# A change to a kernel

A Trainium2 kernel in Tile for eight cores. Each change is traced through the code before it is run; then its result is given, and at the end why.

## The inputs

From the reference program:

~~~python
D_MODEL = 1024
BATCH = 1
SEQ = 512
DEPTH = 2
GRID_W = 64
CTX_LEN = 256
ROPE_BASE = 10000.0
EPS = 1e-6
NEG = -1e30
N_MOD = 9
D_GROUP = D_MODEL // 4
MLA_HEADS = 4
MLA_NOPE = 64
MLA_ROPE = 32
MLA_V = 64
MLA_Q_RANK = 192
MLA_KV_RANK = 128
SC_WIDTH = D_GROUP
SC_K = 3
WA_HEADS = 4
WA_KV_HEADS = 2
WA_HEAD_DIM = 64
WINDOW = 128
BLOCK = 128
CF_WIDTH = D_GROUP
CF_K = 31
D_FF = 2816
IN_SIZES = (MLA_Q_RANK, MLA_KV_RANK, MLA_ROPE, 3 * SC_WIDTH,
            WA_HEADS * WA_HEAD_DIM, 2 * WA_KV_HEADS * WA_HEAD_DIM, 2 * CF_WIDTH)
D_IN = sum(IN_SIZES)
D_MIX = MLA_HEADS * MLA_V + SC_WIDTH + WA_HEADS * WA_HEAD_DIM + CF_WIDTH
kernel_name = "hybrid_parallel_group_dit_block"
_drawn_inputs = setup_float32
def setup_float32(seed: int = 0) -> dict:
    key = jax.random.key(0)
    ks = iter(jax.random.split(key, 40))
    f32 = jnp.float32
    def nrm(shape, scale):
        return jax.random.normal(next(ks), shape, f32) * scale
    def gain(shape):
        return 1.0 + 0.05 * jax.random.normal(next(ks), shape, f32)
    L, D = DEPTH, D_MODEL
    return {
        "x": nrm((BATCH, SEQ, D), 1.0),
        "c": nrm((BATCH, D), 1.0),
        "ctx": nrm((BATCH, CTX_LEN, D), 1.0),
        "c_ctx": nrm((D,), 1.0),
        "w_mod": nrm((L, D, N_MOD * D), D ** -0.5),
        "b_mod": nrm((L, N_MOD * D), 0.02),
        "g_ffn1": gain((L, D)),
        "w1_gate": nrm((L, D, D_FF), D ** -0.5),
        "w1_up": nrm((L, D, D_FF), D ** -0.5),
        "w1_down": nrm((L, D_FF, D), D_FF ** -0.5),
        "g_mix": gain((L, D)),
        "w_in": nrm((L, D, D_IN), D ** -0.5),
        "g_mla_q": gain((L, MLA_Q_RANK)),
        "w_mla_uq": nrm((L, MLA_Q_RANK, MLA_HEADS * (MLA_NOPE + MLA_ROPE)), MLA_Q_RANK ** -0.5),
        "g_mla_kv": gain((L, MLA_KV_RANK)),
        "w_mla_ukv": nrm((L, MLA_KV_RANK, MLA_HEADS * (MLA_NOPE + MLA_V)), MLA_KV_RANK ** -0.5),
        "w_sc_conv": nrm((L, SC_K, SC_WIDTH), SC_K ** -0.5),
        "wa_sink": nrm((L, WA_HEADS), 0.5),
        "w_cf_conv": nrm((L, CF_K, CF_WIDTH), CF_K ** -0.5),
        "b_cf_conv": nrm((L, CF_WIDTH), 0.02),
        "g_cf_ln": gain((L, CF_WIDTH)),
        "b_cf_ln": nrm((L, CF_WIDTH), 0.02),
        "w_out": nrm((L, D_MIX, D), D_MIX ** -0.5),
        "g_ffn2": gain((L, D)),
        "w2_gate": nrm((L, D, D_FF), D ** -0.5),
        "w2_up": nrm((L, D, D_FF), D ** -0.5),
        "w2_down": nrm((L, D_FF, D), D_FF ** -0.5),
        "g_final": gain((D,)),
    }
def setup_float32(seed=0):
    import zlib
    import numpy as np
    out = dict(_drawn_inputs(seed))
    spreads = {}
    factors = {'g_mla_q': 8.0,
     'g_mla_kv': 7.487,
     'wa_sink': 64.0,
     'b_cf_conv': 8.0,
     'g_cf_ln': 4.287,
     'b_cf_ln': 8.0}
    for name, (base, spread) in spreads.items():
        noise = np.random.default_rng([zlib.crc32(name.encode()), seed]).standard_normal(out[name].shape)
        drawn = base * np.exp(spread * noise) if base else spread * noise
        out[name] = __import__('jax').numpy.asarray(drawn.astype(out[name].dtype))
    for name, factor in factors.items():
        out[name] = (out[name] * factor).astype(out[name].dtype)
    return out
def setup_inputs():
    return {k: jnp.asarray(v).astype(jnp.bfloat16) for k, v in setup_float32(0).items()}
~~~

## The kernel

This version passes the check below. Parts that the changes do not touch are left out, as marked.

~~~python
import ml_dtypes
import numpy as np
import concourse.bass as bass
from concourse import mybir
F32 = mybir.dt.float32
BF = mybir.dt.bfloat16
F16 = mybir.dt.float16
I32 = mybir.dt.int32
AF = mybir.ActivationFunctionType
OP = mybir.AluOpType
AX = mybir.AxisListType
SH8 = ("core_a", "core_b", "hbm")
GROUP = [list(range(8))]
P = 128
# ... lines 15 to 24 left out
def _rope(d, npart):
    inv = 10000.0 ** (-np.arange(0, d // 2, 2, dtype=np.float32) / np.float32(d // 2))
    nf = d // 4
    cos = np.zeros((8, npart, 64), np.float32)
    sin = np.zeros((8, npart, 64), np.float32)
    perm = np.zeros((P, P), np.float32)
    for p in range(npart):
# ... lines 32 to 36 left out
        for r in range(8):
            pos = np.full(64, r, np.float32) if e < d // 2 else np.arange(64, dtype=np.float32)
            a = (pos * f).astype(np.float32)
            cos[r, p] = np.cos(a)
            sin[r, p] = np.sin(a) * (-1.0 if first else 1.0)
# ... lines 42 to 45 left out
        self.W = 5 * n
class Half:
    def __init__(self, name, v, h, ex, rc, part):
        self.name, self.v, self.h, self.ex, self.rc, self.part = name, v, h, ex, rc, part
class Coro:
    def __init__(self, prio, gen):
# ... lines 52 to 64 stand in the diff
        c = Coro(prio, gen)
        c.eng, c.need = eng, need
        self.fired.append((c, 0.0))
    def settle(self, end):
        for what, delay in self.fired:
            if isinstance(what, Coro):
                what.ready = end
                self.live.append(what)
            else:
                self.events[what] = end + delay
        del self.fired[:]
    def run(self):
        self.settle(0.0)
        del self.steps[:]
        while self.live:
            cand = []
            for c in self.live:
                if all(w in self.events for w in c.waits) and self.banks + c.need <= 7:
                    ready = max([c.ready, self.clock[c.eng]] + [self.events[w] for w in c.waits])
                    cand.append((ready, c))
# ... lines 85 to 91 stand in the diff
            del self.steps[:]
            try:
                y = next(c.gen)
                y = y if isinstance(y, tuple) else (y,)
                c.eng, lat, c.waits = y + (0.0, ())[len(y) - 1:]
                c.need = 0
                if c.eng[-1].isdigit():
                    c.need, c.eng = int(c.eng[-1]), c.eng[0]
            except StopIteration:
# ... lines 101 to 114 stand in the diff
    def __getattr__(self, name):
        fn, key, model = getattr(self.eng, name), self.key, self.model
        def call(out, *a, **k):
            src = a[0] if a and hasattr(a[0], "shape") else out
            n = int(np.prod((src if name.startswith("reduce") or name == "tensor_reduce" else out).shape[1:]))
            if key == "S":
                dur = 0.07 + n * 0.00083 + (0.1 if "bias" in k else 0.0)
            elif key == "G":
                dur = 0.1 + n * 0.0024
            else:
                dur = 0.07 + n * 0.00104
            model.cost(key, dur)
            return fn(out, *a, **k)
        return call
def kernel(tc, ins, outs):
    nc = tc.nc
    T = nc.tensor
    model = Model()
    V, S, G = (Timed(e, k, model) for e, k in ((nc.vector, "V"), (nc.scalar, "S"), (nc.gpsimd, "G")))
    fire, spawn = model.fire, model.spawn
# ... lines 135 to 137 left out
    tabs_np = np.stack([cM, sM, cW, sW], axis=2).reshape(8 * P, 4 * 64)
    mask_np = np.zeros((8, 2, P, 512), np.float32)
    kp = np.arange(512)
    for r in range(8):
        for hf in range(2):
            for row in range(P):
                q = r * 64 + hf * 32 + row % 32
                mask_np[r, hf, row] = np.where(np.abs(kp - q) <= 128, 0.0, -1e30)
    tabs_d = nc.inline_tensor(tabs_np, name="rope_tabs")
    mask_d = nc.inline_tensor(mask_np.transpose(0, 2, 1, 3).reshape(8 * P, 1024).astype(bf), name="win_mask")
    cst_np = np.zeros((P, 6, P), np.float32)
    cst_np[:, 0] = np.eye(P)
# ... lines 150 to 154 left out
    L = Stream("L", 64, 0)
    C = Stream("C", 32, 1)
    with tc.sbuf_pool(name="const", bufs=1) as cp, tc.sbuf_pool(name="wts", bufs=1) as wp, \
# ... lines 158 to 160 left out
        def ps(dt=F32):
            model.banks += 1
            return pp.tile([P, 512 if dt == F32 else 1024], dt, tag="ps", name="ps")
        def sb(shape, dt, tag, bufs=2):
            return kp_.tile(shape, dt, tag=tag, name=tag, bufs=bufs)
        latest = [None]
        ORDER = mybir.DependencyInfo(mybir.DependencyClass.NoSync, mybir.DependencyReason.SCHED_ONLY)
        def mm(out, lhsT, rhs, start, stop):
            latest[0] = T.matmul(out, lhsT, rhs, start=start, stop=stop, skip_group_check=True).ins.name
            model.cost("T", max(0.0266, int(np.prod(rhs.shape[1:])) * 0.000513))
        def warm(k):
            for _ in range(k):
                T.matmul(scratch[:, 0:256], identb, cstf[:, 0:256], start=True, stop=True, skip_group_check=True)
        model.warm = warm
        def tr(out, in_, ident):
            T.transpose(out, in_, ident)
            model.cost("T", 0.066)
        def rel(n=1):
            model.banks -= n
        pid_sp = nc.sync.partition_id()
# ... lines 181 to 186 left out
        cst = cp.tile([P, 6, P], BF, name="cst")
        cstf = cst[:].rearrange("p a b -> p (a b)")
        identb = cst[:, 0, :]
        ones = cst[:, 1, :]
        ones64 = cst[:, 2, :]
        xt = {}
        for st, src in ((L, "x"), (C, "ctx")):
            t = sb([P, 2, 8, 64], F16, "vc_L" if st is L else "vt_L", 1)[:].rearrange("p a b c -> p (a b c)").bitcast(BF)
            xt[st.name] = t
        nc.sync.dma_start(out=xt["L"][:64, 0:1024], in_=ins["x"][0, :, :])
        nc.scalar.dma_start(out=cstf[:, 0:2 * P], in_=cst_d[:, 0:2 * P])
        last = []
# ... lines 199 to 204 stand in the diff
        def sdma(out, in_, **kw):
            tc.add_manual_dep(nc.sync.dma_start(out=out, in_=in_, **kw).ins, last[-1].name, ORDER)
        sent = []
        def exchange(stream, out, src, **how):
            with tc.collective(replica_groups=GROUP, shared_outs=[out], sems=1, stream=stream) as cc:
                (rv,) = cc.sems
                inc = cc.remote_dma_broadcast_einops(out, src, remote_sem=rv, **how)
                cc.wait_inc(rv, inc, acquire=[out])
            if sent:
                tc.add_manual_dep(cc.last_trigger.ins, sent[-1].name, ORDER)
# ... lines 215 to 225 stand in the diff
        def load_va(l, e):
            ra = cp.tile([96, P], BF, name=f"ra{l}")
            e(out=ra[0:72, :], in_=ins["b_mod"][l].rearrange("(a p) -> a p", p=P))
            for k, nm in enumerate(("g_ffn1", "g_mix", "g_ffn2")):
                e(out=ra[72 + 8 * k:80 + 8 * k, :], in_=ins[nm][l].rearrange("(a p) -> a p", p=P))
            raw["a", l] = ra
        def load_vb(l, e):
            rb = cp.tile([85, P], BF, name=f"rb{l}")
            G.memset(rb[:], 0.0)
            e(out=rb[0:62, :], in_=ins["w_cf_conv"][l].rearrange("k (t p) -> (k t) p", p=P))
            e(out=rb[62:68, :], in_=ins["w_sc_conv"][l].rearrange("k (t p) -> (k t) p", p=P))
            for k, nm in enumerate(("b_cf_conv", "g_cf_ln", "b_cf_ln")):
                e(out=rb[68 + 2 * k:70 + 2 * k, :], in_=ins[nm][l].rearrange("(t p) -> t p", p=P))
            e(out=rb[74:75, :], in_=ins["g_mla_kv"][l:l + 1, :])
            e(out=rb[75:76, :], in_=ins["g_mla_q"][l:l + 1, 0:128])
            e(out=rb[76:77, 0:64], in_=ins["g_mla_q"][l:l + 1, 128:192])
            if l == 1:
                e(out=rb[77:85, :], in_=ins["g_final"].rearrange("(a p) -> a p", p=P))
            raw["b", l] = rb
        def make_vec(k, l):
            n = 96 if k == "a" else 85
            pt = ps(dt=BF)
            tr(pt[:, 0:n], raw[k, l][:, :], identb[0:n, 0:n])
            v = cp.tile([P, n], F32, name=f"v{k}{l}")
            V.tensor_copy(v[:], pt[:, 0:n])
            rel()
            (vA if k == "a" else vB)[l] = v
        load_va(0, nc.gpsimd.dma_start)
# ... lines 254 to 259 left out
        ident16 = cp.tile([P, P], F16, name="ident16")
        perm16 = cp.tile([P, 2, P], F16, name="perm16")
        tabs = cp.tile([P, 4, 64], F32, name="tabs")
        mask = cp.tile([P, 2, 512], BF, name="mask")
        def sigmoid(out, x):
            m = out.shape[0]
            S.activation(out, x, AF.Relu, bias=k44[0:m])
            S.activation(out, out, AF.Exp, scale=-1.0)
            S.activation(out, out, AF.Ln, scale=float(np.exp(np.float32(44.0))), bias=kone[0:m])
            S.activation(out, out, AF.Exp, scale=-1.0)
        def rsqrt(src, w, scale, tag):
            a = sb([P, w], F32, tag, 1)[:]
            S.activation(a, src, AF.Ln, scale=scale, bias=keps[:])
# ... lines 273 to 281 left out
        def mod_mm(l, a, b):
            k = b - a
            pm = ps()
            for i in range(k):
                mm(pm[:, 4 * i:4 * i + 4], big[:, (a + i) * P:(a + i + 1) * P], cs16[:], True, True)
            v = pm[:, 0:4 * k].rearrange("p (a b) -> p a b", b=4)
            lo = sb([P, 24, 2], F32, "modlo", 1)
            S.copy(lo[:, 0:k, :], v[:, :, 2:4])
            mine = sb([P, 24, 2], F32, "modmine", 2)
# ... lines 291 to 298 stand in the diff
            base = a // 8
            red = sb([P, 24, 2], F32, "modred", 1)
            V.tensor_reduce(red[:].rearrange("p a b -> p (a b)"), every[:].rearrange("p r f -> p f r"), AX.X, OP.add)
            V.tensor_tensor(mods[l][:, a:b, :], red[:], vA[l][:, a:b].unsqueeze(2).to_broadcast([P, k, 2]), OP.add)
            A = cp.tile([P, 8, 2], F32, name=f"A{l}_{base}")
# ... lines 304 to 307 left out
            if base != 3:
                Gx = cp.tile([P, 8, 2], F32, name=f"G{l}_{base}")
# ... lines 310 to 312 left out
            fire("mod", l, base, delay=0.8)
# ... lines 314 to 316 left out
        ffw, mixw = {}, {}
        def load_gu(l, w):
            wg = wp.tile([P, 8, 352], BF, tag="wg", name="wg", bufs=2)
            wu = wp.tile([P, 8, 352], BF, tag="wu", name="wu", bufs=2)
            for t, nm in ((wg, "gate"), (wu, "up")):
                src = ins[f"w{w}_{nm}"][l].rearrange("(c p) f -> p c f", p=P)
# ... lines 323 to 336 stand in the diff
            for b in ((1184, 1248), (1248, 1184)):
                wdma(out=wi[:, :, b[0]:b[0] + 64], in_=src[:, :, b[1]:b[1] + 64])
# ... lines 339 to 345 stand in the diff
            wdma(out=wuq[:, 0, :], in_=ins["w_mla_uq"][l, 0:128, :])
            wdma(out=wuq[0:64, 1, :], in_=ins["w_mla_uq"][l, 128:192, :])
            wukv = wp.tile([P, 512], BF, tag="wukv", name="wukv", bufs=1)
            wdma(out=wukv[:], in_=ins["w_mla_ukv"][l])
            sink = wp.tile([P, 1], BF, tag="sink", name="sink", bufs=1)
# ... lines 351 to 357 stand in the diff
            wdma(out=wo[:, 2:4, :], in_=w[256:512].rearrange("(c p) f -> p c f", p=P))
            wdma(out=wo[:, 6:8, :], in_=w[768:1024].rearrange("(c p) f -> p c f", p=P))
            wdma(out=wo[:, 0:2, :], in_=w[0:256].rearrange("(c p) f -> p c f", p=P))
            for kv in range(2):
# ... lines 362 to 367 stand in the diff
            V.tensor_copy(wkr[:].rearrange("p c (a b) -> p c a b", a=4),
                          wi[:, :, 320:352].unsqueeze(2).to_broadcast([P, 8, 4, 32]))
            mixw[l]["wkr"] = wkr
            fire("wi", l)
        def prep_abs(l):
            m = mixw[l]
            wuq, wukv = m["wuq"], m["wukv"]
            sinkf = wp.tile([P, 1], F32, tag="sinkf", name="sinkf", bufs=1)
            V.tensor_copy(sinkf[:], m["sinkb"][:])
            wvc = wp.tile([P, 4, 64], BF, tag="wvc", name="wvc", bufs=1)
            V.tensor_copy(wvc[:], wukv[:].rearrange("p (h s d) -> p h s d", h=4, s=2)[:, :, 1, :])
            wqT = wp.tile([64, 4, 256], BF, tag="wqT", name="wqT", bufs=1)
            wkT = wp.tile([64, 4, P], BF, tag="wkT", name="wkT", bufs=1)
            pt = ps(dt=BF)
            for h in range(4):
                for k in range(2):
                    tr(pt[0:64, h * 256 + k * P:h * 256 + (k + 1) * P], wuq[:, k, h * 96:h * 96 + 64], identb)
            S.copy(wqT[:], pt[0:64, 0:1024].rearrange("p (h r) -> p h r", h=4))
            pt = ps(dt=BF)
            for h in range(4):
                tr(pt[0:64, h * P:(h + 1) * P], wukv[:, h * P:h * P + 64], identb)
            S.copy(wkT[:], pt[0:64, 0:512].rearrange("p (h r) -> p h r", h=4))
            rel(2)
            yield "T1"
            wab = wp.tile([P, 2, 2, 4, P], F16, tag="wab", name="wab", bufs=1)
            wqr = wp.tile([P, 2, 4, 32], F16, tag="wqr", name="wqr", bufs=1)
            for k in range(2):
                gq = vB[l][:, 75 + k:76 + k]
                pa = ps()
                for h in range(4):
                    mm(pa[:, h * P:(h + 1) * P], wqT[:, h, k * P:(k + 1) * P], wkT[:, h, :], True, True)
                pav = pa[:, :].rearrange("p (h c) -> p h c", h=4)
                S.activation(wab[:, 0, k], pav, AF.Copy, scale=gq)
                V.scalar_tensor_tensor(wab[:, 1, k], pav, gq, wab[:, 0, k], OP.mult, OP.subtract)
                V.tensor_scalar(wqr[:, k], wuq[:, k, :].rearrange("p (h e) -> p h e", h=4)[:, :, 64:96], gq, None, OP.mult)
                rel()
# ... lines 404 to 410 stand in the diff
                g = G.tensor_tensor(dg[:, k:k + 2, :], identb.unsqueeze(1).to_broadcast([P, 2, P]),
                                vB[l][:, k:k + 2].unsqueeze(2).to_broadcast([P, 2, P]), OP.mult)
                tc.add_manual_dep(g.ins, latest[0], ORDER)
                yield "G"
            fire("dg", l)
# ... lines 416 to 419 left out
        L.h = cp.tile([P, 8, 64], F32, name="h_L")
        C.h = cp.tile([P, 8, 32], F32, name="h_C")
        L.gath = rcL[:, 0:8 * L.W].rearrange("p (r f) -> p r f", r=8)
        C.gath = rcC[:, :, 0:C.W]
        for st in (L, C):
            st.edge = cp.tile([P, 10, 64], F16, name="edge_" + st.name)
            G.memset(st.edge[:, 0, :], 0.0)
            G.memset(st.edge[:, 9, :], 0.0)
# ... lines 428 to 434 left out
        for i in range(2):
            part = cp.tile([P, 8, 8, 32], F16, name=f"part_L{i}")
            halves.append(Half(f"L{i}", 0, L.h[:, :, 32 * i:32 * i + 32],
                               exL[:, 2048 * i:2048 * i + 2048].rearrange("p (r f) -> p r f", r=8),
                               rcL[:, 2048 * i:2048 * i + 2048].rearrange("p (r f) -> p r f", r=8), part[:]))
        part = cp.tile([P, 8, 8, 32], F16, name="part_C")
        HC = Half("C", 1, C.h[:], exC[:], rcC[:], part[:])
        def load_h(st):
            pt = ps(dt=BF)
            for c in range(8):
                tr(pt[:, c * st.n:(c + 1) * st.n], xt[st.name][: st.n, c * P:(c + 1) * P], identb[: st.n, : st.n])
# ... lines 446 to 461 left out
        def normed(hs, A, *key):
            t = []
            def pre():
                t.append(times(hs.h, A, hs.name))
                fire("hA", hs.name, *key)
                return
                yield
            spawn(hs.prio, pre(), "V")
            r = yield from norm_r(hs.h, 32, hs.name)
            yield "V", 0.0, (("hA", hs.name) + key,)
            return t[0], r.unsqueeze(1).to_broadcast([P, 8, 32])
        def pre_mix(hs, st, hf, l):
            yield "S", 0.0, (("mod", l, 3),)
            q = slice(32 * hf, 32 * hf + 32)
            A, B, _ = coef(l, 3, hs.v)
            t, r = yield from normed(hs, A, l, 3)
            V.tensor_tensor(t, t, r, OP.mult)
            V.tensor_tensor(st.yh[:, :, q], t, B.to_broadcast([P, 8, 32]), OP.add)
            fire("yh", hs.name, l)
# ... lines 481 to 483 left out
            fire("yl", hs.name, l)
        def resid(h, src, Gv, tag):
            V.tensor_tensor(h, h, src if Gv is None else times(src, Gv, tag), OP.add)
        def ffn(st, l, w):
            base = 0 if w == 1 else 6
            prio = st.prio
            y = sb([P, 8, 32], F16, "y_" + st.name, 1)
            if (l, w) == (0, 1):
                yield "S"
                r = yield from norm_r(st.h, 32, st.name)
                yield "V"
                t = times(st.h, r.unsqueeze(1), st.name)
                yield "V", 0.0, (("mod", l, base),)
                A, B, Gv = coef(l, base, st.v)
                V.tensor_tensor(t, t, A.to_broadcast([P, 8, 32]), OP.mult)
            else:
                yield "S", 0.0, (("mod", l, base),)
                A, B, Gv = coef(l, base, st.v)
# ... lines 502 to 509 stand in the diff
            def post(f, fm, pg, pu):
                t = sb([P, 256], F32, "fa", 4)[0:fm]
                sigmoid(t, pg[0:fm, 0:256])
# ... lines 513 to 516 left out
                V.tensor_tensor(hid[0:fm, f, :], t, pu[0][0:fm, 0:256], OP.mult)
                rel()
                fire("hid", f, *key)
            for f in range(3):
                fm = FT[f]
                pg = ps()
                for c in range(8):
                    mm(pg[0:fm, 0:256].rearrange("p (r t) -> p r t", t=32), wg[:, c, f * P:f * P + fm],
                       st.ex[:, :, c * 32:(c + 1) * 32], c == 0, c == 7)
                pu = []
                spawn(prio, post(f, fm, pg, pu), "S")
                yield "T1"
                pu.append(ps())
                for c in range(8):
                    mm(pu[0][0:fm, 0:256].rearrange("p (r t) -> p r t", t=32), wu[:, c, f * P:f * P + fm],
                       st.ex[:, :, c * 32:(c + 1) * 32], c == 0, c == 7)
                fire("u", f, *key)
                yield "T1", 0.0, ((("d", l, w), ("hid", 0) + key, ("hid", 1) + key, ("hid", 2) + key) if f == 2 else ())
            wd = ffw[l, w][2]
            def evac(j, pd, eng):
                o = st.part[:, :, j, :]
                i_ = pd[:, 256 * (j % 2):256 * (j % 2) + 256].rearrange("p (r t) -> p r t", r=8)
                if eng == "V":
# ... lines 540 to 544 left out
                fire("pt", j, *key)
                return
                yield
            for j in range(0, 8, 2):
                pd = ps()
                for i in range(2):
                    for f in range(3):
                        fm = FT[f]
                        mm(pd[:, 256 * i:256 * i + 256], wd[0:fm, f, (j + i) * P:(j + i + 1) * P], hid[0:fm, f, :], f == 0, f == 2)
                spawn(prio, evac(j, pd, "S"), "S")
                spawn(prio, evac(j + 1, pd, "V"), "V")
                if j < 6:
# ... lines 557 to 565 stand in the diff
            yield "V"
            resid(st.h, psum[:, 0:256].rearrange("p (c t) -> p c t", c=8), None, st.name)
            rel()
# ... lines 569 to 571 left out
        def mix_in(st, l):
            n, v, prio = st.n, st.v, st.prio
            nm = st.name
            full = not (v == 1 and l == 1)
            lat = v == 0
            hn = ("L0", "L1") if lat else ("C",)
            yield "T1", 0.0, (("wi", l),) + tuple(("yh", k, l) for k in hn)
            m = mixw[l]
            wi, wkr = m["wi"], m["wkr"]
# ... lines 581 to 584 left out
            def cols(a):
                return lambda c: wi[:, c, a:a + P]
            pX = ps()
            pay = sb([P, st.W], F16, "pay_" + nm, 1)
            X = pX[:, 0:8 * n].rearrange("p (a t) -> p a t", t=n)
            pL = []
            def latents():
                X = pL[0][:, 0:3 * n].rearrange("p (a t) -> p a t", t=n)
                sq = sb([P, 3, n], BF, "lsq" + nm, 1)
                S.activation(sq[:, 2], X[:, 2], AF.Square, scale=128 ** -0.5)
                if full:
                    S.activation(sq[:, 0:2], X[:, 0:2], AF.Square, scale=192 ** -0.5)
                yield "T1"
# ... lines 598 to 675 left out
            if full:
                for hl in range(2):
                    proj(X[:, 4 + hl], cols(1120 + hl * P))
            def keys_part():
                if lat:
                    z16 = sb([P, 4, n], F16, "z16", 1)
                    S.copy(z16[:], X[:, 3:7])
                    S.copy(pay[:, 4 * n:5 * n], X[:, 7])
                    rel()
                    yield "T1"
                    pr = ps()
                    R = pr[:, 0:4 * n].rearrange("p (a t) -> p a t", t=n)
                    mm(R[:, 0], perm16[:, 0, :], z16[:, 0], True, True)
                    mm(R[:, 1:4], perm16[:, 1, :], z16[:, 1:4], True, True)
                    yield "V"
                    t1, t2 = (sb([P, 256], F32, "fa", 4)[:].rearrange("p (a t) -> p a t", a=4) for _ in range(2))
                    V.tensor_tensor(t1[:, 0], z16[:, 0], tabs[:, 0, :], OP.mult)
                    V.tensor_tensor(t1[:, 1:4], z16[:, 1:4], tabs[:, 2:3, :].to_broadcast([P, 3, n]), OP.mult)
                    V.tensor_tensor(t2[:, 0], R[:, 0], tabs[:, 1, :], OP.mult)
                    V.tensor_tensor(t2[:, 1:4], R[:, 1:4], tabs[:, 3:4, :].to_broadcast([P, 3, n]), OP.mult)
                    V.tensor_tensor(pay[:, 2 * n:4 * n].rearrange("p (a t) -> p a t", a=2), t1[:, 0:4:3], t2[:, 0:4:3], OP.add)
                    rel()
                else:
                    S.copy(pay[:, 2 * n:4 * n].rearrange("p (a t) -> p a t", a=2), X[:, 3:7:3])
                    S.copy(pay[:, 4 * n:5 * n], X[:, 7])
                fire("pay", 0, nm, l)
# ... lines 702 to 704 left out
                yield "V" if lat else "S"
                for hl in range(2):
                    for kv in range(2):
                        h = kv * 2 + hl
                        pr_ = slice(64 * kv, 64 * kv + 64)
                        if lat:
                            V.tensor_tensor(st.qblk[pr_, :, h, :], blk(t1[pr_, 1 + hl]), blk(t2[pr_, 1 + hl]), OP.add)
                        else:
                            S.copy(st.qblk[pr_, :, h, :], blk(X[pr_, 4 + hl]))
                if not lat:
                    rel()
                fire("qw", nm, l)
# ... lines 717 to 724 stand in the diff
            yield "T1"
            pZ = ps()
            Z = pZ[:, 0:4 * n].rearrange("p (a t) -> p a t", t=n)
            for i in range(4):
                proj(Z[:, i], cols(1632 + i * P))
                if i < 3:
                    yield "T"
            edge = sb([P, 2, 2, 16], F16, "edge" + nm, 1)
            def gate():
# ... lines 734 to 738 left out
                yield "G"
                G.tensor_copy(edge[:, :, 0, 0:15], st.upad[:, :, 15:30])
                G.tensor_copy(edge[:, :, 1, 0:15], st.upad[:, :, n:n + 15])
                fire("edge", nm, l)
            spawn(prio + 0.3, gate(), "S")
            yield "T1"
            pY = ps()
            Y = pY[:, 0:6 * n].rearrange("p (a t) -> p a t", t=n)
            for i in (2, 3, 4, 5, 0, 1):
# ... lines 748 to 753 stand in the diff
            st.bg = sb([P, 2, n], F32, "bg_" + nm, 1)
            S.copy(st.bg[:], Y[:, 0:2])
            yield "V"
            V.tensor_tensor(st.tpad[:, :, 1:n + 1], cg[:], Y[:, 4:6], OP.mult)
            rel()
# ... lines 759 to 766 stand in the diff
            yield "V", 0.0, (("gath", st.name, l),)
            if st is L:
                vc = sb([P, 2, 8, n], F16, "vc_L", 1)[:]
            else:
                vc = sb([P, 256], F32, "fa", 4)[:].bitcast(F16).rearrange("p (s r t) -> p s r t", s=2, r=8)
            V.tensor_copy(vc[:, 0], st.gath[:, :, 0:n])
            V.tensor_copy(vc[:, 1], st.gath[:, :, 4 * n:5 * n])
            vf = vc.rearrange("p s r t -> p (s r t)")
            yield "T1"
            pt = ps(dt=F16)
            for b in range(2 * nb):
                tr(pt[:, b * P:(b + 1) * P], vf[:, b * P:(b + 1) * P], ident16[:])
# ... lines 779 to 783 left out
            fire("vt", st.name, l)
        def convs(st, l):
            n = st.n
            nm = st.name
            yield "G", 0.0, (("halo", nm, l), ("dg", l))
            def e(i):
                return st.edge[:, bass.ds(pid_g + i, 1), :].rearrange("p o (a s k) -> p (o a) s k", a=2, s=2)
            G.tensor_copy(st.upad[:, :, 0:15], e(0)[:, :, 1, 0:15])
            G.tensor_copy(st.upad[:, :, 15 + n:30 + n], e(2)[:, :, 0, 0:15])
            G.tensor_copy(st.tpad[:, :, 0:1], e(0)[:, :, 1, 15:16])
            G.tensor_copy(st.tpad[:, :, n + 1:n + 2], e(2)[:, :, 0, 15:16])
            yield "T1"
# ... lines 796 to 798 left out
            for t in range(2):
                for k in range(31):
                    if k % 8 == 7:
                        yield "T"
# ... lines 803 to 843 left out
        def attn(st, l, hf, kind):
# ... lines 845 to 879 left out
            nmx = sb([P, 1], F32, tag + "nm", 1)
# ... lines 881 to 885 left out
                V.tensor_tensor(nmx[:], nmx[:], m["nsink"][:], OP.min)
# ... lines 887 to 905 left out
            yield "T1"
            pt = ps(dt=F16)
            for b in range(o // P):
                tr(pt[:, b * P:(b + 1) * P], p[:, b * P:(b + 1) * P], ident16[:])
# ... lines 910 to 915 left out
            yield "T1", 0.0, tuple(("vt", s.name, l) for s in srcs)
# ... lines 917 to 920 left out
            if not mla:
# ... lines 922 to 926 left out
                fire("att", nm, l, hf, kind)
# ... lines 928 to 932 left out
            yield "T1"
# ... lines 934 to 940 left out
                pr_ = slice(64 * hh, 64 * hh + 64)
                S.copy(mix[pr_, 0:2, q], pvv[pr_, :, hh, :])
            rel()
# ... lines 944 to 950 stand in the diff
            O = po[:, 0:256].rearrange("p (j t) -> p j t", t=32)
            order = (2, 3, 6, 7, 4, 5, 0, 1)
            for j in range(8):
                for i, c in enumerate(order):
                    mm(O[:, j], mixw[l]["wo"][:, c, j * P:(j + 1) * P], st.mix[:, c, q], i == 0, i == 7)
# ... lines 956 to 958 left out
            fire("mo", half.name, l)
        def final(half, hf):
            yield "S"
            t, r = yield from normed(half, vB[1][:, 77:85].unsqueeze(2), 2, 0)
            yo = sb([P, 8, 32], BF, "y_" + half.name, 1)
            V.tensor_tensor(yo[:], t, r, OP.mult)
            yield "T2"
            row = slice(32 * hf, 32 * hf + 32)
            for k, cp_ in enumerate((V.tensor_copy, S.copy)):
                pt = ps(dt=BF)
                for c in range(4):
                    tr(pt[0:32, c * P:(c + 1) * P], yo[:, 4 * k + c, :], identb)
                cp_(ot[row, 512 * k:512 * k + 512], pt[0:32, 0:512])
            rel(2)
            yield "P", 0.0, (("a2a", "L1", 1, 2),)
            gather(half.name, og[row], ot[row])
            dst = outs[0][0].rearrange("(r h t) d -> h t r d", h=2, t=32)[hf]
# ... lines 976 to 979 left out
        def half_stream(i):
# ... lines 981 to 983 left out
            for l in range(2):
                yield from ffn(hs, l, 1)
                yield from pre_mix(hs, L, i, l)
                yield from mix_out(L, hs, i, l)
                yield from ffn(hs, l, 2)
            if og is None:
                og_ = wp.tile([P, 8, 1024], BF, tag="wo", name="og", bufs=1)
                og = og_[0:64]
                ot = wp.tile([P, 3, 1024], BF, tag="wd", name="wd", bufs=2)[:, 0, :]
            yield from final(hs, i)
        def ctx_stream():
# ... lines 995 to 1007 stand in the diff
        def lat_mix():
            for l in range(2):
                yield "P", 0.0, (("yh", "L0", l),)
                L.mix = sb([P, 8, 64], F16, "mix_L", 1)
                yield from mix_in(L, l)
        def chain(*gens):
            for g in gens:
                yield from g
        def nsink(l):
            t = wp.tile([P, 1], F32, tag="nsink", name="nsink", bufs=1)
            V.tensor_scalar(t[:], mixw[l]["sink"][:], -1.0, None, OP.mult)
# ... lines 1019 to 1092 stand in the diff
            (3, chain(values(L, 0), values(L, 1))),
            (4, chain(attn(L, 0, 0, "a"), attn(L, 1, 0, "a"))),
            (5, chain(attn(L, 0, 0, "w"), attn(L, 1, 0, "w"))),
            (6, chain(convs(L, 0), convs(L, 1))),
            (7, chain(attn(L, 0, 1, "a"), attn(L, 1, 1, "a"))),
            (8, chain(attn(L, 0, 1, "w"), attn(L, 1, 1, "w"))),
            (9, chain(values(C, 0), values(C, 1))),
            (HC, ctx_stream()),
# ... lines 1101 to 1107 stand in the diff
        with tc.manual_schedule(engines={E.PE, E.Activation, E.DVE}):
            model.run()
~~~

## The check

Each version is built for the chip and then run in the instruction-level simulator with its race detector on. The run must end, and the outputs must be finite and agree with the reference within bounds. A version can fail by a data race, a semaphore race, a deadlock, NaN or inf, wrong values, a read of memory that it has not written, or a refusal by the build. The simulator fills memory that was never written with NaN and refuses most reads of bytes that still belong to an earlier tile. Tile gives a tile its slot at its first write; tiles of one tag take their slots in the order in which the code first writes them, while other ready work may be reordered; a deadlock over slots is found when the kernel is built.

## Change 1, to the kernel above

~~~diff
--- before.py
+++ after.py
@@ -52,13 +52,26 @@
         self.prio, self.gen, self.ready, self.waits, self.eng, self.need = prio, gen, 0.0, (), "P", 0
 class Model:
     def __init__(self):
-        self.clock = dict.fromkeys("TSVGP", 0.0)
+        self.clock = dict.fromkeys("TSVGPXD", 0.0)
+        self.now = 0.0
         self.live, self.events, self.fired, self.steps, self.banks = [], {}, [], [], 0
     def cost(self, eng, dur):
         if self.steps and self.steps[-1][0] == eng:
             self.steps[-1][1] += dur
         else:
             self.steps.append([eng, dur])
+    def at(self):
+        return self.now + sum(d for _, d in self.steps)
+    def load(self, us):
+        self.clock["D"] = max(self.clock["D"], self.at() + 1.5) + us
+    def loaded(self, *name):
+        self.events[name] = self.clock["D"] + 0.5
+    def comm(self, els):
+        t, x = self.at(), self.clock
+        x["X"] = max(x["X"], t + 0.75) + (0.5 if x["D"] > t else 0.0) + 0.0057 * els
+        return x["X"] + 0.35 - t
+    def hop(self, eng):
+        return 0.2 if eng == "T" else 0.14
     def fire(self, *name, delay=0.0):
         self.fired.append((name, delay))
     def spawn(self, prio, gen, eng="P", need=0):
@@ -85,7 +98,7 @@
             assert cand, [(c.waits, c.eng, c.need) for c in self.live] + [self.banks]
             first = min(r for r, _ in cand) + 0.03
             start, c = min(((r, c) for r, c in cand if r <= first), key=lambda rc: (rc[1].prio.prio if isinstance(rc[1].prio, Half) else rc[1].prio, rc[0]))
-            lat, done = 0.0, False
+            lat, done, self.now = 0.0, False, start
             idle = start - self.clock["T"]
             if c.eng == "T" and idle > 0.9:
                 self.warm(int(0.5 * idle / 0.15))
@@ -101,14 +114,14 @@
                 done = True
             t, prev = start, None
             for eng, dur in self.steps:
-                t = max(t + (0.12 if prev else 0.0), self.clock[eng]) + dur
+                t = max(t + (self.hop(prev) if prev else 0.0), self.clock[eng]) + dur
                 self.clock[eng], prev = t, eng
             del self.steps[:]
-            self.settle(t + 0.12)
+            self.settle(t + (self.hop(prev) if prev else 0.0))
             if done:
                 self.live.remove(c)
             else:
-                c.ready = t + lat + (0.0 if prev == c.eng else 0.12)
+                c.ready = t + lat + (0.0 if prev in (c.eng, None) else self.hop(prev))
 class Timed:
     def __init__(self, eng, key, model):
         self.eng, self.key, self.model = eng, key, model
@@ -199,6 +212,7 @@
         SYNC = mybir.DependencyInfo(mybir.DependencyClass.Sync, mybir.DependencyReason.DATA)
         def wdma(out, in_, **kw):
             d = nc.sync.dma_start(out=out, in_=in_, **kw)
+            model.load(0.1 + int(np.prod(out.shape)) * 2 / 350e3)
             if len(last) > 3:
                 tc.add_manual_dep(d.ins, last[-2].name, SYNC)
             last.append(d.ins)
@@ -215,11 +229,13 @@
             if len(sent) > 1:
                 tc.add_manual_dep(cc.barrier_signals[0], sent[-2].name, ORDER)
             sent.append(cc.last_trigger.ins)
+            return model.comm(int(np.prod(out.shape[1:])) // 8 * (2 if out.dtype == F32 else 1))
         def gather(stream, out, src):
-            exchange(stream, out, src, repeat="R p f -> S p R f")
+            return exchange(stream, out, src, repeat="R p f -> S p R f")
         def load_wmod(l, a, b):
             for k in range(a, b, 12):
                 wdma(out=big[:, k * P:(k + 12) * P], in_=ins["w_mod"][l, :, k * P:(k + 12) * P])
+                model.loaded("wmod", l, k)
         load_wmod(0, 0, 24)
         nc.scalar.dma_start(out=xt["C"][:32, 0:1024], in_=ins["ctx"][0, :, :])
         vA, vB, raw = [None, None], [None, None], {}
@@ -291,8 +307,7 @@
             V.tensor_tensor(mine[:, 0:k, :], v[:, :, 0:2], lo[:, 0:k, :], OP.add)
             rel()
             every = sb([P, 8, 48], F32, "modall", 1)
-            gather("M", every[:], mine[:].rearrange("p a b -> p (a b)"))
-            return every
+            return every, gather("M", every[:], mine[:].rearrange("p a b -> p (a b)"))
         AB = {}
         def mod_red(l, a, b, every):
             k = b - a
@@ -323,14 +338,14 @@
                 for a in (0, 4):
                     wdma(out=t[:, a:a + 4, :], in_=src[:, a:a + 4, :])
             ffw[l, w] = [wg, wu, None]
-            fire("gu", l, w, delay=5.0)
+            model.loaded("gu", l, w)
         def load_d(l, w):
             wd = wp.tile([P, 3, 1024], BF, tag="wd", name="wd", bufs=2)
             for a in (0, 1):
                 wdma(out=wd[:, a, :], in_=ins[f"w{w}_down"][l, a * P:(a + 1) * P])
             wdma(out=wd[0:96, 2, :], in_=ins[f"w{w}_down"][l, 256:352])
             ffw[l, w][2] = wd
-            fire("d", l, w, delay=2.5)
+            model.loaded("d", l, w)
         def load_wi(l):
             wi = wp.tile([P, 8, 2144], BF, tag="wi", name="wi", bufs=1)
             src = ins["w_in"][l].rearrange("(c p) f -> p c f", p=P)
@@ -339,7 +354,8 @@
             for a in range(0, 8, 2):
                 for b in (slice(0, 1184), slice(1312, 2144)):
                     wdma(out=wi[:, a:a + 2, b], in_=src[:, a:a + 2, b])
-            mixw[l] = dict(wi=wi)
+            mixw.setdefault(l, {})["wi"] = wi
+            model.loaded("wil", l)
         def load_ab(l):
             wuq = wp.tile([P, 2, 384], BF, tag="wuq", name="wuq", bufs=1)
             G.memset(wuq[64:128, 1, :], 0.0)
@@ -351,7 +367,8 @@
             for h in range(4):
                 sdma(out=sink[32 * h:32 * h + 32, :], in_=ins["wa_sink"][l:l + 1, h:h + 1].to_broadcast([32, 1]),
                      allow_slow_non_contiguous=True)
-            mixw[l].update(wuq=wuq, wukv=wukv, sinkb=sink)
+            mixw.setdefault(l, {}).update(wuq=wuq, wukv=wukv, sinkb=sink)
+            model.loaded("ab", l)
         def load_wo(l):
             wo = wp.tile([P, 8, 1024], BF, tag="wo", name="wo", bufs=1)
             w = ins["w_out"][l]
@@ -362,6 +379,7 @@
                 wdma(out=wo[64 * kv:64 * kv + 64, 4:6, :],
                                   in_=w[512 + 128 * kv:640 + 128 * kv].rearrange("(c p) f -> p c f", p=64))
             mixw[l]["wo"] = wo
+            model.loaded("wo", l)
         def prep_wkr(l):
             wi = mixw[l]["wi"]
             wkr = wp.tile([P, 8, P], BF, tag="wkr", name="wkr", bufs=1)
@@ -404,7 +422,6 @@
                 yield "T1"
             m.update(wab=wab, wqr=wqr, sink=sinkf, wvc=wvc)
             fire("abs", l)
-        AG = 2.6
         dg = big[:, 0:68 * P].rearrange("p (k j) -> p k j", j=P)
         def prep_dg(l):
             for k in range(0, 68, 2):
@@ -502,8 +519,8 @@
                 t, r = yield from normed(st, A, l, base)
                 V.tensor_tensor(t, t, r, OP.mult)
             V.tensor_tensor(y[:], t, B.to_broadcast([P, 8, 32]), OP.add)
-            gather(st.name, st.ex, y[:].rearrange("p c t -> p (c t)"))
-            yield "T1", AG, (("gu", l, w),)
+            lat = gather(st.name, st.ex, y[:].rearrange("p c t -> p (c t)"))
+            yield "T1", lat, (("gu", l, w),)
             wg, wu, _ = ffw[l, w]
             hid = sb([P, 3, 256], F16, "hid", 2)
             key = (st.name, l, w)
@@ -557,9 +574,9 @@
                     yield "T1"
             fire("ffn", st.name, l, w)
             yield "P", 0.0, tuple(("pt", j) + key for j in range(8))
-            exchange(st.name, st.rc, st.part.rearrange("p r c t -> p r (c t)"), rearrange="R P S F -> S P R F")
+            lat = exchange(st.name, st.rc, st.part.rearrange("p r c t -> p r (c t)"), rearrange="R P S F -> S P R F")
             fire("a2a", *key)
-            yield "T1", 2.8
+            yield "T1", lat
             psum = ps()
             for q in range(8):
                 mm(psum[:, 0:256], ident16[:], st.rc[:, q, :], q == 0, q == 7)
@@ -717,8 +734,7 @@
             spawn(prio - 0.3, keys_part(), "S")
             def send():
                 yield "P", 0.0, (("pay", 0, nm, l), ("pay", 1, nm, l))
-                gather(nm, st.gath, pay[:])
-                fire("gath", nm, l, delay=AG)
+                fire("gath", nm, l, delay=gather(nm, st.gath, pay[:]))
             spawn(prio - 0.3, send())
             if not full:
                 return
@@ -748,6 +764,7 @@
                 proj(Y[:, i], cols(352 + i * P))
                 if i != 1:
                     yield "T"
+            fire("yproj", nm, l)
             yield "S"
             cg = sb([P, 2, n], F32, "cg" + nm, 1)
             S.copy(cg[:], Y[:, 2:4])
@@ -759,8 +776,7 @@
             yield "G"
             G.tensor_copy(edge[:, :, :, 15], st.tpad[:, :, 1:n + 1:n - 1])
             yield "P", 0.0, (("edge", nm, l),)
-            gather(nm + "e", st.edge[:, 1:9, :], edge[:].rearrange("p a b c -> p (a b c)"))
-            fire("halo", nm, l, delay=2.2)
+            fire("halo", nm, l, delay=gather(nm + "e", st.edge[:, 1:9, :], edge[:].rearrange("p a b c -> p (a b c)")))
         def values(st, l):
             n = st.n
             nb = st.N // P
@@ -944,7 +960,7 @@
             fire("att", nm, l, hf, kind)
         def mix_out(st, half, hf, l):
             nm = st.name
-            yield "T1", 0.0, (("conv", nm, l), ("att", nm, l, hf, "a"), ("att", nm, l, hf, "w"))
+            yield "T1", 0.0, (("wo", l), ("conv", nm, l), ("att", nm, l, hf, "a"), ("att", nm, l, hf, "w"))
             _, _, Gv = coef(l, 3, st.v)
             q = slice(32 * hf, 32 * hf + 32)
             po = ps()
@@ -995,13 +1011,14 @@
             yield "P", 0.0, (("h0",),)
             HC.prio = C.prio = -0.5
             yield from ffn(HC, 0, 1)
+            HC.prio = C.prio = 2.5
             C.mix = sb([P, 8, 32], F16, "mix_C", 1)
             yield from pre_mix(HC, C, 0, 0)
             yield from mix_in(C, 0)
-            HC.prio = 10
+            HC.prio = -0.5
             yield from mix_out(C, HC, 0, 0)
             yield from ffn(HC, 0, 2)
-            HC.prio = -0.5
+            HC.prio = C.prio = -0.5
             yield from ffn(HC, 1, 1)
             yield from pre_mix(HC, C, 0, 1)
             yield from mix_in(C, 1)
@@ -1019,74 +1036,76 @@
             mixw[l]["nsink"] = t
         def mods3(l, which):
             for a in which:
-                ev = mod_mm(l, a, a + 24)
-                yield "V", AG
+                yield "T1", 0.0, (("wmod", l, a), ("wmod", l, a + 12), ("va", l))
+                ev, lat = mod_mm(l, a, a + 24)
+                yield "V", lat
                 mod_red(l, a, a + 24, ev)
-                yield "T1"
-        def prep():
-            yield "T3"
+        def start():
+            yield "T3", 3.5
             load_h(L)
             load_h(C)
-            ev = mod_mm(0, 0, 24)
+            ev, _ = mod_mm(0, 0, 24)
             make_vec("a", 0)
+            fire("va", 0)
             fire("h0")
             yield "V", 0.9
             mod_red(0, 0, 24, ev)
-            yield "V"
+            yield "V", 3.0
+            V.tensor_copy(ident16[:], identb)
+            yield from mods3(0, (24, 48))
+        def loads():
+            load_gu(0, 1)
             load_d(0, 1)
             wdma(out=cstf[:, 2 * P:], in_=cst_d[:, 2 * P:])
+            load_ab(0)
             load_wmod(0, 24, 72)
             load_vb(0, sdma)
+            model.loaded("vb", 0)
             load_wi(0)
             sdma(out=tabs[:].rearrange("p a b -> p (a b)"), in_=tabs_d[bass.ds(pid_sp * P, P), :])
-            load_ab(0)
+            load_wo(0)
+            sdma(out=mask[:].rearrange("p a b -> p (a b)"), in_=mask_d[bass.ds(pid_sp * P, P), :])
+            load_gu(0, 2)
+            load_d(0, 2)
+            load_va(1, sdma)
+            load_vb(1, sdma)
+            model.loaded("vb", 1)
             for st in (L, C):
                 G.memset(st.qblk[:], 0.0)
                 G.memset(st.qrblk[:], 0.0)
-            yield "V", 3.0
-            V.tensor_copy(ident16[:], identb)
-            yield "T1", 5.0
-            yield from mods3(0, (24, 48))
-            make_vec("b", 0)
-            V.tensor_copy(perm16[:], cst[:, 3:5, :])
-            load_wo(0)
-            sdma(out=mask[:].rearrange("p a b -> p (a b)"), in_=mask_d[bass.ds(pid_sp * P, P), :])
-            spawn(20, prep_dg(0), "G")
-            yield "V", 10.0
-            prep_wkr(0)
-            yield "T2"
-            yield from prep_abs(0)
-            nsink(0)
-            load_gu(0, 2)
-            load_va(1, sdma)
-            load_vb(1, sdma)
-            load_d(0, 2)
             yield "P", 0.0, tuple(("ffn", s, 0, 1) for s in ("L0", "L1", "C"))
             load_gu(1, 1)
             load_d(1, 1)
-            yield "P", 0.0, (("q", "L", 0), ("q", "C", 0))
+            yield "P", 0.0, (("dgdone", "L", 0), ("dgdone", "C", 0))
+            load_wmod(1, 0, 72)
+            yield "P", 0.0, (("yproj", "L", 0), ("yproj", "C", 0), ("q", "L", 0), ("q", "C", 0))
             load_wi(1)
             load_ab(1)
-            yield "T2", 0.0, (("dgdone", "L", 0), ("dgdone", "C", 0))
-            load_wmod(1, 0, 72)
-            make_vec("a", 1)
-            make_vec("b", 1)
-            yield "T1", 22.0
-            yield from mods3(1, (0, 24, 48))
-            spawn(20, prep_dg(1), "G")
-            yield "V"
-            prep_wkr(1)
-            yield "T2", 0.0, (("mo", "L0", 0), ("mo", "L1", 0), ("mo", "C", 0))
+            yield "P", 0.0, (("mo", "L0", 0), ("mo", "L1", 0), ("mo", "C", 0))
             load_wo(1)
-            yield from prep_abs(1)
-            nsink(1)
             yield "P", 0.0, tuple(("ffn", s, 0, 2) for s in ("L0", "L1", "C"))
             load_gu(1, 2)
             load_d(1, 2)
+        def prep(l):
+            if l:
+                yield "T1", 0.0, (("vb", 1), ("dgdone", "L", 0), ("dgdone", "C", 0))
+                make_vec("a", 1)
+                fire("va", 1)
+            yield "T1", 0.0, (("vb", l), ("mod", l, 6))
+            make_vec("b", l)
+            spawn(20, prep_dg(l), "G")
+            if l == 0:
+                yield "V"
+                V.tensor_copy(perm16[:], cst[:, 3:5, :])
+            yield "V", 0.0, (("wil", l),) + ((("yproj", "L", 0), ("yproj", "C", 0)) if l else ())
+            prep_wkr(l)
+            yield "T2", 0.0, (("ab", l),) + ((("mo", "L0", 0), ("mo", "L1", 0), ("mo", "C", 0)) if l else ())
+            yield from prep_abs(l)
+            nsink(l)
         for k, x in enumerate((halves[0], halves[1], L, HC, C)):
             x.prio = (0, 1, 2, 10, 10)[k]
-        load_gu(0, 1)
         for p_, g in (
+            (-2, loads()),
             (0, half_stream(0)),
             (1, half_stream(1)),
             (2, lat_mix()),
@@ -1101,7 +1120,10 @@
             (11, attn(C, 0, 0, "a")),
             (12, attn(C, 0, 0, "w")),
             (13, convs(C, 0)),
-            (-1, prep()),
+            (-1, start()),
+            (1.5, prep(0)),
+            (1.5, prep(1)),
+            (1.4, mods3(1, (0, 24, 48))),
         ):
             spawn(p_, g)
         E = mybir.EngineType
~~~

### Trace

1. Diff in order.
 - `Model`: clocks `X` and `D`, `now`, `at`, `load`, `loaded`, `comm`, `hop`. Issue order, and through `idle` the number of warm-up matmuls.
 - `run`: `self.now = start`; hop delays replace 0.12.
 - `wdma` books load time; `exchange` and `gather` return a latency; `load_wmod` marks `("wmod", l, k)`.
 - `mod_mm` returns a pair.
 - `load_gu`, `load_d`, `load_wi`, `load_ab`, `load_wo` mark events; `mixw.setdefault`.
 - `AG` removed; ffn, `send` and the halo use returned latencies.
 - `fire("yproj")` after the Y projections.
 - `mix_out` waits on `("wo", l)`.
 - `HC.prio` and `C.prio` change.
 - `prep()` splits into `start`, `loads`, `prep(0)`, `prep(1)` and `mods3(1, ...)`; `load_gu(0, 1)` moves into `loads`. Tags concerned include `wg`, `wu`, `wd`, `wi`, `wuq`, `wo`, `wkr`, and the tile `big`.

2. Model arithmetic. On the first step of `start`, no instruction is issued, so `prev` is None. Does `hop(None)` break anything? `settle` uses `if prev else 0.0`, and `c.ready` tests `prev in (c.eng, None)`. Both guard it. `comm` needs `out.shape` and `out.dtype`; every `out` is a tile or a view with both. For `every[:]` the shape is (128, 8, 48): 384 // 8 = 48, doubled to 96 for F32, a float latency. Closed.

3. Callers of the changed returns. `mod_mm` is called as `ev, lat` in `mods3` and `ev, _` in `start`. `send` and the halo call `gather` inside `fire`; the event is settled after that step, so the collective is traced before any reader resumes. `final` ignores the return. All printed uses of `AG` are replaced.

4. Event names. `mods3(0, (24, 48))` waits on `("wmod",0,24)`, `(0,36)`, then `(0,48)`, `(0,60)`; `load_wmod(0, 24, 72)` produces exactly 24, 36, 48, 60. For l = 1, `load_wmod(1, 0, 72)` gives 0, 12, 24, 36, 48, 60, matching a = 0, 24, 48. `("va",0)` comes from `start`, `("va",1)` from `prep(1)`. `("vb",l)`, `("wil",l)`, `("ab",l)`, `("wo",l)` are all marked in `loads`. `mod_red` fires base `a // 8`: 48 gives 6, which `prep(l)` awaits. Every new name has a producer.

5. Can the coroutines wait in a ring, tripping `assert cand`? `loads` has priority -2 and all start on "P", so it runs first, through both first-layer FFN loads. Its stages then need ffn (0,1), dgdone, yproj with q, mo, and ffn (0,2). ffn (0,1) needs `gu`/`d` (0,1) and mod (0,0). dgdone needs `convs`, hence `dg` from `prep(0)` and the halos. None needs a layer-1 load. `prep(1)` makes `vA[1]` after `vb` and dgdone, `mods3(1)` follows, and then `prep(1)` passes `("mod",1,6)`. No ring.

6. First writes before reads. `load_ab(0)` now precedes `load_wi(0)`: both use `setdefault`, so neither erases the other. `load_wo(0)` indexes `mixw[0]` after both. `ffw[0,1][2]` is set by `load_d(0,1)` in the first step. `perm16` is written in `prep(0)` before `prep_wkr(0)` fires `wi`, which `mix_in` awaits. `nsink(l)` runs in the same step as the end of `prep_abs`, so `abs` is settled only after it exists.

7. Is `ident16` written before its first matmul? `start` copies it 3.0 after `mod_red(0, 0, 24)`. The first FFN waits for mod (0,0), delayed 0.8, then a gather over 256 elements per source (at least 0.75 + 1.46 + 0.35), then 48 gate/up matmuls at about 0.13 and 24 more down, then an exchange before `mm(psum..., ident16...)`. That is well past 3.0 in the model, so the copy is traced first.

8. `big` reuse. `prep_dg(0)` writes columns 0 to 8703; `load_wmod(0)` fills up to 9215. It is spawned after `("mod",0,6)`, thus after both remaining `mod_mm` reads. `load_wmod(1)` waits for both dgdone events. `prep_dg(1)` waits for `("mod",1,6)`, and `mods3(1)` takes 0, 24, 48 in sequence. Readers of each content are traced before the next writer, and Tile orders them with semaphores.

9. Weight slots. `wi` has one buffer: layer 1 is loaded after q and yproj of L and C. `fire("yproj")` stands after the last `proj(Y...)`, and C at layer 0 is `full`, so it reaches that line. `prep_wkr(1)` waits for the same two events, after the key projections that precede Y. `wuq` and `wukv` of layer 0 are read last by `prep_abs(0)`, which q of layer 0 presumably follows through `abs` (the waiting line is left out). `wg`, `wu`, `wd` have two buffers: (0,1) and (0,2) fill them, (1,1) waits for all ffn (0,1), (1,2) for all ffn (0,2). `wo` layer 1 waits for all three `mo`. No load sits on a slot whose reader is traced later.

10. DMA chain. `wdma` waits on the DMA two back with SYNC. `load_wmod(1)` now precedes `load_wi(1)`, so the `wi` load waits behind the convolutions. Does anything in the convolutions need `wi` of layer 1? No: halos and `dg` only. Nothing on DVE is queued for `wi` early either, since `prep_wkr(1)` awaits `wil` and yproj. No cycle.

11. Shared activation tags under the new order. `hid` has 2 buffers for three streams, and C's ffn (0,2) now runs at -0.5. A third `hid` write queued before the first stream's down matmuls could hang DVE. A stream fills `hid` from its three gate/up pairs, about 6.3 of TensorE time, and down takes about 3; the lowest priority number goes first on T, so the first stream's down tends to be issued before a third stream finishes its first up. The same applies to `fa` with 4 buffers. The printed lines show no forced overlap, but the exact order cannot be derived, with attention bodies left out.

12. Banks. Each `make_vec` now has its own "T1", `mods3` has a "T1" before each `mod_mm`, and `start` keeps "T3" with the same contents; `mod_mm` releases its bank before `make_vec` takes one. The gate stays at 7.

13. Operands. No new kind of compute instruction appears: issue places move, the number of warm-up matmuls may change, and the memsets stay on GpSimd in SBUF. Collectives stay chained through `sent` in traced order on every core, so all cores agree.

14. Weighing. Names, first writes and weight slots close. The riskiest new access is `load_wi(1)` into the single `wi` slot, closed by the yproj and q waits. The residual risk is a slot deadlock on `hid` or `fa` from reordering, which nothing printed forces. The forecast is a pass.

Verdict before the run: it passes the check (chance of passing: 75 in 100).

### Result

The version deadlocked.

~~~text
concourse.bass_interp.DeadlockException: Deadlock detected!
Tile wg_2896 (needed by I-2898, InstDMACopy from kernel.py::214) is waiting for a slot of tag 'wg' (without tag= or offset=, a tile's tag is its name) of pool 'wts' (bufs=2); all of that tag's slots are held by wg_237, wg_929.
Tile hid_2555 (needed by I-2592, InstTensorTensor from kernel.py::140) is waiting for a slot of tag 'hid' (without tag= or offset=, a tile's tag is its name) of pool 'work' (bufs=2); all of that tag's slots are held by hid_2330, hid_2521.
If the tiles on a line above must be live at the same time, raise bufs= for their tag or give some of them another tag.
Core 0, ins I-2616, InstTensorTensor from kernel.py::140 deadlocked waiting for instruction I-2592, InstTensorTensor from kernel.py::140 to start in instruction I-2616
Core 0, ins I-2617, InstTensorTensor from kernel.py::140 deadlocked waiting for instruction I-2616, InstTensorTensor from kernel.py::140 to complete in instruction I-2617
Core 0, ins I-2651, InstMatmult from kernel.py::182 deadlocked waiting for instruction I-2592, InstTensorTensor from kernel.py::140 to complete in instruction I-2651
Core 0, ins I-2652, InstMatmult from kernel.py::182 deadlocked waiting for instruction I-2617, InstTensorTensor from kernel.py::140 to complete in instruction I-2652
Core 0, ins I-2652, InstMatmult from kernel.py::182 deadlocked waiting for instruction I-2651, InstMatmult from kernel.py::182 to start in instruction I-2652
Core 0, ins I-2653, InstMatmult from kernels/kernel.p
~~~

## Trying a fix

Step 11 found this fault and dismissed it. The message has hid_2330 and hid_2521 holding both hid slots while I-2592 writes hid_2555; wg_2896 waits downstream, and the last line is cut. Each of three streams needs one live hid, so a repair supplies bufs=3.

~~~diff
--- before.py
+++ after.py
@@ -523,5 +523,5 @@
             yield "T1", lat, (("gu", l, w),)
             wg, wu, _ = ffw[l, w]
-            hid = sb([P, 3, 256], F16, "hid", 2)
+            hid = sb([P, 3, 256], F16, "hid", 3)
             key = (st.name, l, w)
             def post(f, fm, pg, pu):
~~~

A stream opens its next hid only after its earlier down matmuls are traced, so L0, L1 and C never have more than three live and the slot wait goes. The issue order stays the same. The new cost is 3 * 256 * 2 = 1536 bytes per partition, and the total cannot be summed with lines left out. A second slot wait, on fa or an attention tag, may have been hidden. A pass is somewhat more likely than not. Chance of passing: 66 in 100.

The patched version was refused by the build.

~~~text
ValueError: Not enough space for pool "work" with 37.125 kb per partition, max_allocated=0 in MemoryType.SB. There was 37.0625 kb per partition left
Pool allocated at kernel.py:171
~~~

### A second try, on top of the first

The run does not refute the first cause; the patch fell short on space, so the deadlock was not run again. The pool "work" now needs 37.125 kb per partition against 37.0625 kb left, 0.0625 kb or 64 bytes too much. The third hid added 3 * 256 * 2 = 1536 bytes. A repair can free 64 bytes in that pool. The tag modmine holds two buffers of 24 * 2 * 4 = 192 bytes, and one is enough: mods3 and start trace mod_red of a block before the next mod_mm in the same chain, and the layer-1 chain waits for dgdone. The reduction reads every, which already waits for the broadcast of mine, and modall itself has one buffer. Shrinking fa or an activation tag would cut overlap that the streams use.

~~~diff
--- before.py
+++ after.py
@@ -304,5 +304,5 @@
             lo = sb([P, 24, 2], F32, "modlo", 1)
             S.copy(lo[:, 0:k, :], v[:, :, 2:4])
-            mine = sb([P, 24, 2], F32, "modmine", 2)
+            mine = sb([P, 24, 2], F32, "modmine", 1)
             V.tensor_tensor(mine[:, 0:k, :], v[:, :, 0:2], lo[:, 0:k, :], OP.add)
             rel()
~~~

The pool falls by 192 bytes to 36.9375 kb, below 37.0625 kb, and hid keeps three buffers, one per stream. The new wait is on the DVE write of mine, for a broadcast whose result the preceding mod_red on the same queue has already consumed, so it closes no ring. The issue order stays the same. What remains is a later slot deadlock, on fa or a left-out attention tag, that the hid stop hid. Chance of passing: 70 in 100.

The patched version passed the check.

The run confirms that three `hid` slots end the deadlock and that one `modmine` slot frees the space; `modmine` was not tested alone, and nothing ran on a chip. The patch cures the fault and gives up a second `modmine` buffer. "already waits for the broadcast of mine" is too strong: that wait counts arrivals here, not this core's pushes to its peers. `fa` has four slots and no count either.

## Why change 1 failed

Under `manual_schedule` the traced order is kept on the three engines that it names. A tile's first write that waits for a slot therefore holds everything behind it on its engine, and this is a deadlock when the last readers that would free the slot need something behind it. In the message I-2616 and I-2617 stand behind I-2592, and the matmul I-2652 waits for I-2617. No line protected `hid`; only the order that the older timings gave did. A second rule showed in the first try: one pool's tags, each times its `bufs`, must fit the space left.

On a chip. The build stops while the instructions are being ordered, so no program exists and nothing reaches a chip.

The trace in hindsight. Step 11 went wrong. It named this hang, then discounted it with "the first stream's down tends to be issued before a third stream finishes its first up". That is a tendency of a picker, not a line that enforces it. The step's ground, that the lowest priority number goes first on T, holds only in part: `run` takes the earliest ready time, and priority decides only among candidates within 0.03 of it.

The step looked at C's ffn (0, 2). The third `wg` tile is loaded only once every ffn (0, 1) has been traced, and in the message it is numbered after all three `hid` tiles. That points to ffn (0, 1), where `HC.prio` was -0.5 before the change too.

The printed code showed the gap. The last stage before down waits for `("d", l, w)` and three `hid` events, so a stream can stall there while others proceed. Beyond the waits, the candidate test checks only `self.banks + c.need <= 7`. Three streams against two slots was therefore enough to ask for a bound, and a third slot supplies it, since each stream holds one `hid` at a time.

Step 14 then named the `wi` slot as riskiest and left `hid` as a residual risk. Step 9's "No load sits on a slot whose reader is traced later" holds for `wg` too, since `load_gu(1, 1)` is traced after every ffn (0, 1); a load can still hang behind readers that are themselves stalled.

The space could not be read from the printed lines. With both edits the pool needs 36.9375 kb of the 37.0625 kb left, so 128 bytes per partition remain.

To carry over. When a change alters the costs or priorities of a build-time picker whose order is then fixed, check for each tag shared by several coroutines that the number of coroutines or some printed condition limits live tiles to `bufs`, or that the older tiles' last readers need nothing behind the waiting write; a likely order is not such a condition. Where `bufs` is raised instead, the pool's space has to be counted too.
